# A change to a kernel

A Trainium2 kernel in Tile. Each change is traced through the code before it is run; then its result is given, and at the end why.

## The inputs

From the reference program:

~~~python
D_MODEL = 1024
BATCH = 1
SEQ = 256
DEPTH = 2
N_HEADS = 16
HEAD_DIM = D_MODEL // N_HEADS
CONV_WIDTH = 31
D_FF = ((8 * D_MODEL // 3) + 127) // 128 * 128
N_EXPERTS = 8
TOP_K = 2
Q_BLOCK = 128
EPS = 1e-6
N_A_LAYERS = (DEPTH + 1) // 2
N_B_LAYERS = DEPTH - N_A_LAYERS
N_DENSE = (DEPTH + 1) // 2
N_MOE = DEPTH // 2
FORGET_BIAS_MEAN = 2.0
DEPTH_2 = 1
HEAD_DIM_2 = 64
MIX_WIDTH = D_MODEL
ATT_HEADS = 8
GDN_HEADS = 8
ATT_WIDTH = ATT_HEADS * HEAD_DIM_2
GDN_WIDTH = GDN_HEADS * HEAD_DIM_2
MOBA_BLOCK = 256
MOBA_TOPK = 3
MOBA_QCHUNK = 32
GDN_CHUNK = 64
CONV_WIDTH_2 = 4
D_FF_2 = 4 * D_MODEL
REL_BUCKETS = 32
REL_MAX_EXACT = 16
REL_MAX_DIST = 128
IN_SIZES = [ATT_WIDTH, ATT_WIDTH, ATT_WIDTH, 3 * GDN_WIDTH, GDN_WIDTH, GDN_HEADS, GDN_HEADS]
IN_COLS = sum(IN_SIZES)
_drawn_inputs = setup_inputs
def setup_inputs(seed=0):
    out = dict(first_inputs(seed))
    for name, value in second_inputs(seed + 1).items():
        if name != "x":
            out[name + "_2"] = value
    return out
def setup_inputs(seed=0):
    import zlib
    import numpy as np
    out = dict(_drawn_inputs(seed))
    spreads = {}
    factors = {}
    for name, (base, spread) in spreads.items():
        noise = np.random.default_rng([zlib.crc32(name.encode()), seed]).standard_normal(out[name].shape)
        drawn = base * np.exp(spread * noise) if base else spread * noise
        out[name] = __import__('jax').numpy.asarray(drawn.astype(out[name].dtype))
    for name, factor in factors.items():
        out[name] = (out[name] * factor).astype(out[name].dtype)
    return out
~~~

## The kernel

This version passes the check below. Parts that the changes do not touch are left out, as marked.

~~~python
from contextlib import ExitStack
import concourse.bass as bass
import concourse.tile as tile
from concourse import mybir
from concourse._compat import with_exitstack
F32 = mybir.dt.float32
F32R = mybir.dt.float32r
I32 = mybir.dt.int32
AF = mybir.ActivationFunctionType
ALU = mybir.AluOpType
AX = mybir.AxisListType
P = 128
T = 256
D = 1024
KD = D // P
FF = 2816
FF2 = 4096
NE = 8
NH = 16
NH2 = 8
CW = 31
CPAD = CW
SPAN = CW + 1 - 4 + T
# ... lines 24 to 32 left out
    parts = []
# ... lines 34 to 57 left out
    nmain = pos
# ... lines 59 to 85 left out
_MAIN, _COLS, _LEVEL, _LV, _OH, _SEL = _const_tables()
@with_exitstack
def kernel_body(ctx: ExitStack, tc: tile.TileContext, ins: dict, out: bass.AP):
    nc = tc.nc
    pe, act, dve, pool = nc.tensor, nc.scalar, nc.vector, nc.gpsimd
    cpool = ctx.enter_context(tc.tile_pool(name="consts", bufs=1))
    wpool = ctx.enter_context(tc.tile_pool(name="wstream", bufs=4))
    apool = ctx.enter_context(tc.tile_pool(name="acts", bufs=22))
    kpool = ctx.enter_context(tc.tile_pool(name="work", bufs=2))
    spool = ctx.enter_context(tc.tile_pool(name="small", bufs=2))
    psum = ctx.enter_context(tc.tile_pool(name="psum", bufs=4, space=bass.MemoryType.PSUM))
    dpool = ctx.enter_context(tc.tile_pool(name="scratch", bufs=1, space=bass.MemoryType.DRAM))
    uid = [0]
    def nm(s):
        uid[0] += 1
        return f"{s}_{uid[0]}"
    def b4(s, dt=F32, cols=1024):
        return apool.tile([P, cols], dt, tag="b4", name=nm(s))
    def bank(s, tag="mm"):
        return psum.tile([P, 512], F32, tag=tag, name=nm(s))
    def wk(s, cols, dt=F32, rows=P):
        if cols <= 256:
            return kpool.tile([rows, cols], dt, tag="t1", name=nm(s), bufs=7)
        assert cols <= 518
        return kpool.tile([rows, cols], dt, tag="t2", name=nm(s), bufs=9)
    def sm(s, cols, rows=P, bufs=None):
        return spool.tile([rows, cols], F32, tag=s, name=nm(s), **({"bufs": bufs} if bufs else {}))
    def f(ap):
        return ap.bitcast(F32)
    def v3(t, n):
        return t.rearrange("p (a b) -> p a b", b=n)
    last_pe, last_exp = [None], [None]
    def mm(o, l, r, start, stop):
        last_pe[0] = pe.matmul(o, l, r, start=start, stop=stop, skip_group_check=True).ins
    def transpose(o, src):
        last_pe[0] = pe.transpose(o, src, ident).ins
# ... lines 122 to 125 left out
    def tt(o, a, b, op, eng=None):
        return (eng or dve).tensor_tensor(out=o, in0=a, in1=b, op=op)
    def stt(o, a, s, b, op0, op1, **kw):
        return dve.scalar_tensor_tensor(o, a, s, b, op0=op0, op1=op1, **kw)
    def ts(o, a, s1, s2, op0, op1=None, eng=None):
        if op1 is None:
            return (eng or dve).tensor_scalar(o, a, s1, None, op0=op0)
        return (eng or dve).tensor_scalar(o, a, s1, s2, op0=op0, op1=op1)
    def split(hi, lo, src, eng=None):
        return act.activation(hi, src, AF.Copy), tt(lo, src, f(hi), ALU.subtract, eng)
    nmain = _MAIN.shape[1]
    cm = cpool.tile([P, nmain + _NVEC], F32, name="cm")
    nc.sync.dma_start(cm[:, 0:P], ins["c_main"][:, 0:P])
    xs = []
    for tb in range(2):
# ... lines 141 to 147 stand in the diff
    ident = C("ident")
# ... lines 149 to 156 stand in the diff
    def late(fn):
        if anchor[0] is None:
            return fn()
        with tc.issue_after(anchor[0]):
            return fn()
# ... lines 162 to 166 left out
    def load_rest():
        nc.sync.dma_start(cm[:, P:nmain], ins["c_main"][:, P:])
# ... lines 169 to 176 left out
    RAW_BUFS, HL_BUFS, CV = 4, 6, 1024
    def wraw(ap):
        raw = wpool.tile([P, 2048], F32, tag="raw", name=nm("raw"), bufs=RAW_BUFS)
        nc.sync.dma_start(raw, ap)
        return [raw[:, c:c + CV] for c in range(0, 2048, CV)]
    def wraw_act(ap):
        raw = [b4("raw") for _ in range(2)]
# ... lines 184 to 186 left out
    def wload(ap, n, eng=None, raw=None, act_slots=False):
        raw = raw or wraw(ap)
        H, L = [], []
        for e, r in zip(eng if isinstance(eng, tuple) else (eng, eng), raw):
            if act_slots:
                hi, lo = b4("whi", F32R), b4("wlo", F32R)
            else:
                hi = wpool.tile([P, CV], F32R, tag="whi", name=nm("whi"), bufs=HL_BUFS)
                lo = wpool.tile([P, CV], F32R, tag="wlo", name=nm("wlo"), bufs=HL_BUFS)
            with ExitStack() as order:
                for i in hold:
                    order.enter_context(tc.issue_after(i))
                split(hi, lo, r, e)
            for j in range(0, CV, n):
                H.append(hi[:, j:j + n])
                L.append(lo[:, j:j + n])
        return H, L
    def wcols(w, c, eng=None):
        return wload(w[c], 256, eng)
    def wrows(w, c, eng=None):
        return wload(w[c], D, eng)
    def lin_feat(ps_, W, hT):
        for nb in range(2):
            lin_part(ps_[:, nb * T:(nb + 1) * T], W, hT, nb, range(KD))
# ... lines 211 to 214 left out
    def lin_first(tag, W, hT):
        ps_ = [bank(tag)[:, :T] for _ in range(2)]
        for ks in (range(KD // 2), range(KD // 2, KD)):
            for nb in range(2):
                lin_part(ps_[nb], W, hT, nb, ks)
        return ps_
# ... lines 221 to 226 left out
    def lin_small_mm(w, n, hT, R, scale=1.0):
        raw = wpool.tile([P, 2048], F32, tag="raw", name=nm("raw"), bufs=RAW_BUFS)
        nc.sync.dma_start(raw[:, :D], w)
        hi = wpool.tile([P, CV], F32R, tag="whi", name=nm("whi"), bufs=HL_BUFS)
        lo = wpool.tile([P, CV], F32R, tag="wlo", name=nm("wlo"), bufs=HL_BUFS)
        split(hi, lo, raw[:, :D])
        ps_ = bank("psm")
# ... lines 234 to 237 left out
    def lin_tok(ps_, W, hT, n=256):
        for tb in range(2):
# ... lines 240 to 253 left out
    def rsqrt_mean(ss, tb, scale=1.0 / D):
        vv = sm("var", 1, bufs=4)
        varop[0] = ts(vv, ss, scale, EPS, ALU.mult, ALU.add).ins
        r = sm(f"rstd{tb}", 1)
        anchor[0] = pool.tensor_tensor(out=r, in0=vv, in1=mhalf, op=ALU.pow).ins
        return r
    def square_sum(ss, src):
        j = b4("junk")
        act.activation(j[:, :src.shape[-1]], src, AF.Square, accum_out=ss)
    def hT_tiles(s):
        hi = [b4(s + "hi", F32R) for _ in range(2)]
        lo = [b4(s + "lo", F32R) for _ in range(2)]
        return hi, lo
    def hT_view(hi, lo):
        return ([v3(hi[k // 4], T)[:, k % 4, :] for k in range(KD)],
                [v3(lo[k // 4], T)[:, k % 4, :] for k in range(KD)])
    class Feed:
        def __init__(self, *gains):
            self.gains, self.views, self.wait, self.rs, self.bc = gains, None, [], [None, None], {}
            self.early, self.pre = {}, {}
            self.stats, self.stats_late = [], False
        def piece(self, tb, half, x):
            if self.views is None:
                self.views = [hT_view(*hT_tiles("h")) for _ in self.gains]
            ps_ = bank("tr", "acc")
            for i in range(4):
                transpose(ps_[:, i * P:(i + 1) * P], x[:, half * 512 + i * P:half * 512 + (i + 1) * P])
            self.convert(0, tb, half, ps_)
            self.wait += [(g, tb, half, ps_) for g in range(1, len(self.gains))]
            if half == 1:
# ... lines 284 to 289 stand in the diff
                square_sum(ss[:, tb:tb + 1], x)
            self.set_rs(self.rsqrt2(ss, 1.0 / D))
        def rsqrt2(self, ss, scale):
            vv, r = sm("var2", 2), sm("rstd2", 2)
            varop[0] = ts(vv, ss, scale, EPS, ALU.mult, ALU.add).ins
# ... lines 295 to 298 left out
        def convert(self, g, tb, half, ps_):
            hi, lo = self.views[g]
            o = slice(tb * P, (tb + 1) * P)
            parts = [(half * 4 + i, ps_[:, i * P:(i + 1) * P]) for i in range(4)]
            for k, src in parts:
                h = act.activation(hi[k][:, o], src, AF.Copy, scale=self.gains[g](k))
            for k, src in parts:
                l = stt(lo[k][:, o], src, self.gains[g](k), f(hi[k][:, o]), ALU.mult, ALU.subtract)
            if g == 0 and tb and half:
                hold[:] = [h.ins, l.ins]
        def load(self):
            self.pre, self.early = {key: w() for key, w in self.early.items()}, {}
# ... lines 311 to 336 stand in the diff
            self.wait = []
        def stat(self, tb, x):
            ss = sm("ss", 1, bufs=4)
            square_sum(ss, x)
            self.rs[tb] = rsqrt_mean(ss, tb)
        def R(self, scale=1.0):
            if scale not in self.bc:
                if "ps" not in self.bc:
                    self.bc["ps"] = bank("rb")
                    for tb in range(2):
                        mm(self.bc["ps"][:, tb * P:(tb + 1) * P], self.rs[tb].to_broadcast([P, P]), ident, True, True)
                t = kpool.tile([P, T], F32, tag="R", name=nm("R"), bufs=2)
                act.activation(t, self.bc["ps"][:, :T], AF.Copy, scale=scale)
                self.bc[scale] = t
            return self.bc[scale]
        def R2(self, scale=1.0):
# ... lines 353 to 359 stand in the diff
        def quarter(tb, nh):
            s, c = slice(tb * P, (tb + 1) * P), slice(nh * 512, (nh + 1) * 512)
            for i in range(2):
                mm3(acc[tb][nh], (kt[i][0][:, s], kt[i][1][:, s]), (W[0][i][:, c], W[1][i][:, c]),
                    first and i == 0, i == 1)
        def give_after(q, t):
            with ExitStack() as order:
                if give and taken.get(t):
# ... lines 368 to 381 stand in the diff
        new = [b4("x") for _ in range(2)]
        def take(tb, nh):
            c = slice(nh * 512, (nh + 1) * 512)
            return tt(new[tb][:, c], acc[tb][nh], x[tb][:, c], ALU.add).ins
        return new, (take, lambda tb, nh: nxt.piece(tb, nh, new[tb]))
    def add_normed(acc, g, x, nxt):
        new = [b4("x") for _ in range(2)]
        mg = [b4("mg") for _ in range(2)]
        ss = [sm(f"pss{tb}", 2) for tb in range(2)]
        def take(tb, nh):
            c = slice(nh * 512, (nh + 1) * 512)
            square_sum(ss[tb][:, nh:nh + 1], acc[tb][nh])
            if nh == 0:
                ts(ss[tb][:, 0:1], ss[tb][:, 0:1], 1.0 / D, EPS, ALU.mult, ALU.add)
            else:
                sv, r = sm("psv", 1), sm(f"rstdp{tb}", 1)
                stt(sv, ss[tb][:, 1:2], 1.0 / D, ss[tb][:, 0:1], ALU.mult, ALU.add)
                pool.tensor_tensor(out=r, in0=sv, in1=mhalf, op=ALU.pow)
            tt(mg[tb][:, c], acc[tb][nh], g[:, c], ALU.mult)
            if nh == 0:
                return
            for h in range(2):
                c = slice(h * 512, (h + 1) * 512)
                stt(new[tb][:, c], mg[tb][:, c], r, x[tb][:, c], ALU.mult, ALU.add)
                if not nxt:
                    (nc.sync if h else nc.scalar).dma_start(out[tb * P:(tb + 1) * P, c], new[tb][:, c])
            if nxt and tb:
                for q in ((0, 0), (1, 0), (0, 1), (1, 1)):
                    nxt.piece(*q, new[q[0]])
        return new, (take, None)
    rsel = []
    def row_sel():
        if not rsel:
            rsel.append(cpool.tile([P, 16], F32R, name="rsel"))
# ... lines 416 to 428 left out
        act.activation(e, ab, AF.Exp, scale=-1.0)
# ... lines 430 to 479 left out
    def rows_all(acc, W, hT, done, nxt, ahead=(), begin=0):
# ... lines 481 to 490 left out
    def conv_block(x, feed, nxt):
        hT = feed.views[0]
        w_in = ins["conv_w_in"]
        us = [b4("u", cols=2 * (CPAD + T)) for _ in range(4)]
        uv = []
# ... lines 496 to 500 left out
        cv = [v3(co[c // 4], T)[:, c % 4, :] for c in range(8)]
# ... lines 502 to 505 left out
        def shift(cb, scr, two):
            U = [v3(b4("ush")[:, :2 * SPAN], SPAN) for _ in range(2)] if two else [v3(
                wpool.tile([P, 2048], F32, tag="raw", name=nm("ush"), bufs=RAW_BUFS)[:, :4 * SPAN], SPAN)]
# ... lines 509 to 515 left out
            shifted[cb] = [t[:, g, :] for t in U for g in range(n)]
        def taps_pe(cb):
            pc = bank("pc")
            S, U = v3(diag[cb], 32), shifted[cb]
# ... lines 520 to 522 left out
            return pc[:, :T]
        def project(i):
            return [feed.take(("in", 4 * j + i), lambda: wcols(w_in, 4 * j + i, dve)) for j in range(2)]
        def stationaries(i):
            for cb in (2 * i, 2 * i + 1):
# ... lines 528 to 538 stand in the diff
                shift(cb, scr, i == 2)
            stationaries(i)
        pm = bank("pm", "acc")
        sig = [None]
        def first_taps(cb):
            act.activation(cv[cb], taps_pe(cb), AF.Identity, bias=V("conv_b_dw", cb))
        def mean_part(cb):
# ... lines 546 to 554 stand in the diff
                for cb in range(2):
                    first_taps(cb)
            gate_pair(i, ps_)
        with tc.issue_after(sig[0]):
            act.activation(warm, C("eps"), AF.Silu)
# ... lines 560 to 563 left out
        first_taps(3)
        pst = [[bank("pv", "acc") for _ in range(2)] for _ in range(2)]
        one = C("ones")[:, 0:1]
        def total(w, src, first, last):
            for tb in range(2):
# ... lines 569 to 575 stand in the diff
        pc = taps_pe(4)
        mean_part(2)
        mean_part(3)
        act.activation(m4, pm[:, :T], AF.Copy, scale=-1.0 / 512)
        center(4, pc)
        pc = taps_pe(5)
        for g in range(2):
            c, q = co[0][:, g * 512:(g + 1) * 512], sq[0][:, g * 512:(g + 1) * 512]
            tt(v3(c, T), v3(c, T), m4[:, None, :].to_broadcast([P, 2, T]), ALU.add)
            act.activation(q, c, AF.Square)
            tt(q[:, :T], q[:, :T], q[:, T:], ALU.add)
        center(5, pc)
        ahead = [wload(None, D, dve, raws[0])]
        pc = taps_pe(6)
        for cb in (4, 5):
# ... lines 591 to 603 left out
    def conv_tail(x, cv, pst, ahead, raw, nxt):
# ... lines 605 to 608 left out
        for tb in range(2):
            ts(nmean[:, tb:tb + 1], pst[0][tb][:, 0:1], -1.0 / D, None, ALU.mult)
        tt(msq, nmean, nmean, ALU.mult)
        ts(msq, msq, -EPS, None, ALU.add)
        for tb in range(2):
            varop[0] = stt(var[:, tb:tb + 1], pst[1][tb][:, 0:1], 1.0 / D, msq[:, tb:tb + 1], ALU.mult, ALU.subtract).ins
        anchor[0] = pool.tensor_tensor(out=rr, in0=var, in1=mhalf.to_broadcast([P, 2]), op=ALU.pow).ins
        tt(shift_, nmean, rr, ALU.mult)
        for i, c in enumerate((rr, shift_)):
            for tb in range(2):
                mm(pr[:, i * T + tb * P:i * T + (tb + 1) * P], c[:, tb:tb + 1].to_broadcast([P, P]), ident, True, True)
        hi, lo = hT_tiles("c")
# ... lines 621 to 629 stand in the diff
        bo = bc4("bo", "conv_b_out")
        for tb in range(2):
            t = b4("xb")
            tt(t, x[tb], bo, ALU.add)
            xb.append(t)
        cT = hT_view(hi, lo)
        acc = new_acc()
        new, done = add_residual(acc, xb, nxt)
        with tc.issue_after(anchor[0]):
            rows_all(acc, lambda i: wload(ins["conv_w_out"][i], D, None, raw if i == 1 else None), cT, done, nxt, ahead)
        return new
    def ffn_block(x, feed, nxt):
        hT = feed.views[0]
        wg, wu, wd = ins["ffn_w_gate"], ins["ffn_w_up"], ins["ffn_w_down"]
        acc = new_acc()
        n = FF // 256
        new, done = add_residual(acc, x, nxt)
        pend = None
        def down(c, kt):
            W = wrows(wd, c)
            if nxt and c == n - 1:
                nxt.load()
            if c < n - 1:
                lin_rows(acc, W, kt, c == 0)
# ... lines 654 to 664 stand in the diff
            hi = wk("fhi", 512, F32R)
            lo = wk("flo", 512, F32R)
            split(hi, lo, sg)
            if pend:
                down(*pend)
            pend = (c, [(hi[:, j * T:(j + 1) * T], lo[:, j * T:(j + 1) * T]) for j in range(2)])
        down(*pend)
# ... lines 672 to 698 left out
    def att_values(hp, probs, vtok, ohi, olo):
        po = bank("po", "acc")
        pTs = []
        for j in range(2):
            pt = bank("pt")
# ... lines 704 to 714 left out
    def forget_block(x, feed, nxt):
        hkv, hq = feed.views
        w_kvf = ins["w_kvf"]
        wq = ins["w_q"]
        vt = [b4("v") for _ in range(2)]
        kTt = [b4("kT") for _ in range(2)]
# ... lines 721 to 728 left out
        pend = {}
# ... lines 730 to 742 left out
        def forget_gates(nls):
# ... lines 744 to 748 left out
            act.activation(nlc[:, P:], pc[:, P:384], AF.Copy)
            for r in (slice(32, 64), slice(96, 128)):
                tt(nlc[r, P:], pc[r, P:384], f(nlc[r, P:]), ALU.subtract)
            pool.tensor_copy(nlc[:, 0:P], f(nlc[:, P:T]))
        def add_bias(o, h):
            s = slice(h % 2 * 64, h % 2 * 64 + 64)
            mm(o, row_sel()[s, h:h + 1].to_broadcast([64, P]), nlc[s], True, False)
        def values(hp):
# ... lines 757 to 764 stand in the diff
            lin_feat(ps_, wcols(wq, i), hq)
            tt(v3(half(qTt, i), T), v3(ps_, T), feed.R2(0.125), ALU.mult)
        def v_chunk(i):
            ps_ = bank("pv")
            lin_tok(ps_, wcols(w_kvf, 4 + i), hkv)
            for tb in range(2):
                act.activation(vt[tb][:, i * 256:(i + 1) * 256], ps_[:, tb * 256:(tb + 1) * 256], AF.Copy,
                               scale=feed.rs[tb])
        def scores(hp):
            c = slice(hp % 2 * T, (hp % 2 + 1) * T)
            pend[hp] = att_scores(hp, half(qTt, hp // 2)[:, c], half(kTt, hp // 2)[:, c], add_bias,
# ... lines 776 to 784 left out
        acc = new_acc()
        new, done = add_residual(acc, x, nxt)
        rows_all(acc, lambda i: wrows(ins["w_o"], i), oT, done, nxt)
        return new
    NCH = FF // 256
    moe_gu, moe_d = ins["moe_w_gu"], ins["moe_w_down"]
    class RouteFeed(Feed):
        def __init__(self):
            super().__init__()
            self.rw = sm("rw", KD * NE, bufs=1)
            late(lambda: pool.dma_start(self.rw, ins["router_w"]))
            p0 = nmain + _VPOS["ffn_norm"] + KD
            tt(v3(self.rw, NE), v3(self.rw, NE), cm[:, p0:p0 + KD][:, :, None].to_broadcast([P, KD, NE]), ALU.mult, pool)
            self.xh, self.xl = [], []
# ... lines 799 to 830 stand in the diff
        lg = sm("lg", 16, bufs=1)
        sel = sm("sel", 16, bufs=1)
        m8 = sm("m8", 16, bufs=1)
        for tb in range(2):
            c = slice(tb * NE, (tb + 1) * NE)
            with tc.issue_after(varop[0]):
                stt(lg[:, c], feed.pl[:, c], rs[tb], rbias, ALU.mult, ALU.add)
            dve.max(out=m8[:, c], in_=lg[:, c])
        a = v3(lg, NE)[:, :, None, :].to_broadcast([P, 2, NE, NE])
        b = v3(lg, NE)[:, :, :, None].to_broadcast([P, 2, NE, NE])
        gt_, eq_ = wk("rk_gt", 128), wk("rk_eq", 128)
        g4, e4 = [t.rearrange("p (t a b) -> p t a b", t=2, a=NE) for t in (gt_, eq_)]
# ... lines 843 to 862 left out
        def gather(G, n, hi, lo):
            per = 512 // n
            for b in range(KD // per):
                ps_ = bank("xg")
                parts = [(b * per + i, ps_[:, i * n:(i + 1) * n]) for i in range(per)]
# ... lines 868 to 873 left out
                for k, o in parts:
                    stt(lo[k], o, ffn_gain(k), f(hi[k]), ALU.mult, ALU.subtract)
        def scatter_mat(G, GT, r, ps_):
            for tb in range(2):
                pe.transpose(ps_[:, tb * P:(tb + 1) * P], f(G[tb]), ident)
            for tb in range(2):
                mm(ps_[:, 256:257], f(G[tb]), rs[tb], tb == 0, tb == 1)
            act.activation(GT, ps_[:, :T], AF.Copy)
            act.activation(r, ps_[:, 256:257], AF.Copy)
        def gated(sg, pgu, r):
            act.activation(sg, pgu[:, 0:256], AF.Silu, scale=r)
            stt(sg, pgu[:, 256:512], r, sg, ALU.mult, ALU.mult)
        def scatter(acc, yhi, ylo, GT, gate, bk, after=None):
# ... lines 887 to 902 stand in the diff
            mm(pn[:, 0:NE], C("ones"), sel[:, NE:16], False, True)
            cnt = sm("cnt", NE, bufs=1)
            dve.tensor_copy(cnt, pn[:, 0:NE])
            cmax = sm("cmax", 1, bufs=1)
            dve.tensor_reduce(out=cmax, in_=cnt, axis=AX.X, op=MX)
            cint = spool.tile([P, 1], I32, tag="cint", name="cint", bufs=1)
            dve.tensor_copy(cint, cmax)
            def run():
                most = nc.values_load(cint[0:1, 0:1], min_val=0, max_val=T, skip_runtime_bounds_check_because=
                                      "a count of at most 256 tokens, used in a comparison only")
                with tc.If(most > P):
                    pk = sm("pk", 32, bufs=1)
                    pk3 = v3(pk, 4)
# ... lines 916 to 920 left out
                    g2, xh, xl, wh, wl, mt = [b4("ov", F32R) for _ in range(6)]
                    wr, sg = b4("ovw"), b4("ovs")[:, 0:256]
# ... lines 923 to 930 left out
                    with tc.For_i(0, NE) as ev:
# ... lines 932 to 936 left out
                        def half(w, c, h):
                            if w is moe_gu:
                                src = w[bass.ds(ev, 1)].rearrange("e c h p n -> (e c h) p n")[2 * c + h // 2]
                            else:
                                src = w[bass.ds(ev, 1)].rearrange("e c p n -> (e c) p n")[c]
                            h = h % 2
                            nc.sync.dma_start(wr, src[:, h * 1024:(h + 1) * 1024])
                            split(wh, wl, wr)
                        for c in range(NCH):
# ... lines 946 to 954 left out
                            for j in range(2):
                                half(moe_d, c, j)
                                s = slice(j * P, (j + 1) * P)
                                for nh in range(2):
                                    cc = slice(nh * 512, (nh + 1) * 512)
# ... lines 960 to 964 left out
        def start(e):
            if e % 2 == 0:
                jobs["G"] = one_hots(e)
                hi, lo = [[b4("xg", F32R) for _ in range(2)] for _ in range(2)]
                jobs["pair"] = [[t[k // 4][:, (k % 4) * 256:(k % 4 + 1) * 256] for k in range(KD)] for t in (hi, lo)]
                gather(jobs["G"], 256, *jobs["pair"])
            o = slice((e % 2) * P, (e % 2 + 1) * P)
            J = dict(xg=[[t[:, o] for t in h] for h in jobs["pair"]], r=sm("rse", 1, bufs=3),
                     GT=kpool.tile([P, T], F32R, tag="gt", name=nm("GT"), bufs=2),
                     acc=[bank("acc", "acc") for _ in range(2)])
            scatter_mat([t[:, o] for t in jobs["G"]], J["GT"], J["r"], bank("gt"))
            jobs[e] = J
# ... lines 977 to 996 stand in the diff
        pend = None
        start(0)
        for e in range(NE):
            for c in range(NCH):
                J = jobs[e]
                pgu = bank("pgu")
                for m in range(2):
                    W = feed.take((m, e, c), lambda: wload(moe_gu[e][c][m], 512))
                    for j in range(4):
                        k = 4 * m + j
                        mm3(pgu, (J["xg"][0][k], J["xg"][1][k]), (W[0][j], W[1][j]), k == 0, k == KD - 1)
                    if m == 0 and pend:
# ... lines 1009 to 1015 stand in the diff
                    ov = overflow()
                    nm1, den = sm("nm1", 2, bufs=1), sm("den", 2, bufs=1)
                    ex, gates = sm("ex", 16, bufs=1), sm("gates", 16, bufs=1)
                    for tb in range(2):
                        cc = slice(tb * NE, (tb + 1) * NE)
                        ts(nm1[:, tb:tb + 1], m8[:, tb * NE:tb * NE + 1], -1.0, None, ALU.mult)
                        act.activation(ex[:, cc], lg[:, cc], AF.Exp, bias=nm1[:, tb:tb + 1])
                        stt(gates[:, cc], ex[:, cc], 1.0, sel[:, cc], ALU.mult, ALU.mult, accum_out=den[:, tb:tb + 1])
                    dve.reciprocal(out=den, in_=den)
                    for tb in range(2):
                        cc = slice(tb * NE, (tb + 1) * NE)
                        ts(gates[:, cc], gates[:, cc], den[:, tb:tb + 1], None, ALU.mult)
                if (e, c) == (0, 3):
                    ov()
                if e == NE - 1 and c in (1, 4, 7):
# ... lines 1031 to 1040 stand in the diff
            g12 = sm("g12", KD, bufs=1)
            p1_, p2_ = nmain + _VPOS["final_norm"], nmain + _VPOS["pre_mix_norm_2"]
            tt(g12, cm[:, p1_:p1_ + KD], cm[:, p2_:p2_ + KD], ALU.mult, pool)
            super().__init__(lambda k: g12[:, k:k + 1])
            self.xg, self.stats_late = [b4("xgain") for _ in range(2)], True
        def all_stats(self):
            s1, s2, q = [sm(f"fs{i}", 2) for i in range(3)]
            for tb, x in self.stats:
                square_sum(s1[:, tb:tb + 1], x)
                tt(self.xg[tb], x, gfin[0], ALU.mult)
            self.r1 = self.rsqrt2(s1, 1.0 / D)
            for tb in range(2):
                square_sum(s2[:, tb:tb + 1], self.xg[tb])
# ... lines 1054 to 1062 left out
    def mixer_block(x, feed, nxt):
        hT = feed.views[0]
# ... lines 1065 to 1069 left out
        def chunk(i):
            return feed.take(("w", i), lambda: wcols(w, i, dve))
        qkv = [b4("qkv") for _ in range(3)]
        zs = b4("zs")
        aq, ak, av = b4("aq"), b4("ak"), b4("av")
        def gdn_chunk(i):
# ... lines 1076 to 1081 left out
            for c in range(2):
                cb = 2 * i + c
                o = qkv[i // 2][:, ((i % 2) * 2 + c) * T:((i % 2) * 2 + c + 1) * T]
                ts(o, p3_[:, c, 0:T], V("conv_w_2", cb), None, ALU.mult)
                for j in range(1, 4):
                    stt(o, p3_[:, c, j:j + T], V("conv_w_2", j * 12 + cb), o, ALU.mult, ALU.add)
        def silu(i):
            return act.activation(qkv[i], qkv[i], AF.Silu)
        def gate_chunk(i):
            ps_ = bank("pz")
            lin_feat(ps_, chunk(12 + i), hT)
            z = zs[:, i * 512:(i + 1) * 512]
            tt(v3(z, T), v3(ps_, T), feed.R2(), ALU.mult)
# ... lines 1095 to 1100 stand in the diff
        def qk_out(m, i, ps_):
            tt(v3((aq, ak)[m][:, i * 512:(i + 1) * 512], T), v3(ps_, T), feed.R2(1.0 if m else 0.125), ALU.mult)
        def v_chunk(i):
            ps_ = bank("pav")
            lin_tok(ps_, chunk(4 + i), hT)
            for tb in range(2):
                act.activation(av[:, tb * 512 + i * 256:tb * 512 + (i + 1) * 256], ps_[:, tb * 256:(tb + 1) * 256], AF.Copy,
                               scale=feed.rs[tb])
# ... lines 1109 to 1112 left out
        pend = []
        def att_probs(hp):
            pend.append((hp, att_scores(hp, aq[:, hp * T:(hp + 1) * T], ak[:, hp * T:(hp + 1) * T], None, mask_of)))
        def att_out():
            h_, pr = pend.pop(0)
            o = slice(h_ * T, (h_ + 1) * T)
            att_values(h_, pr, [av[:, 0:512], av[:, 512:1024]], ohi[0][:, o], olo[0][:, o])
        def seq(*steps):
            for s_ in steps:
                with tc.issue_after(last_pe[0]):
                    s_()
        first = [qk_mm(0, 0)]
        seq(lambda: first.append(qk_mm(1, 0)))
# ... lines 1126 to 1132 stand in the diff
        pab = bank("pab")
        for tb in range(2):
            pe.transpose(pab[:, tb * 16:(tb + 1) * 16], abT[:16, tb * P:(tb + 1) * P], ident[0:16, 0:16])
        ya = sm("ya", 16, bufs=1)
        beta = sm("beta", 16, bufs=1)
        pab3 = v3(pab[:, :32], 16)
        tt(v3(ya, 8), pab3[:, :, 0:8], dtb[:, None, :].to_broadcast([P, 2, 8]), ALU.add)
        act.activation(v3(beta, 8), pab3[:, :, 8:16], AF.Sigmoid)
# ... lines 1141 to 1144 left out
        stt(v3(gg, 8), v3(gg, 8), -1.0, ea[:, None, :].to_broadcast([P, 2, 8]), ALU.mult, ALU.mult)
        seq(lambda: gdn_chunk(2), lambda: att_probs(0), lambda: v_chunk(0))
        x = feed.base()
        pg = bank("pgc")
        for tb in range(2):
# ... lines 1150 to 1234 left out
        W, V_, WX = b4("Wi"), b4("Vi"), b4("Wx")
# ... lines 1236 to 1311 left out
        acc = [[bank("acc", "acc") for _ in range(2)], None]
# ... lines 1313 to 1331 left out
        acc[1] = [bank("acc", "acc") for _ in range(2)]
# ... lines 1333 to 1421 left out
    def mlp_block(x, feed, nxt):
        hT = feed.views[0]
        gp = bc4("gpost", "post_mlp_norm_2")
        wu, wd = ins["w_up_2"], ins["w_down_2"]
        acc = new_acc()
        n = FF2 // 256
        new, done = add_normed(acc, gp, x, nxt)
        pend = None
        def down(c, kt):
            W = wrows(wd, c)
            if nxt and c == n - 1:
                nxt.load()
            if c < n - 1:
                lin_rows(acc, W, kt, c == 0)
            else:
                finish(acc, W, kt, False, done)
        for c in range(n):
# ... lines 1439 to 1443 left out
            else:
                pu = bank("pu")
                lin_feat(pu, Wu, hT)
                stt(v3(rl, T), v3(pu, T), 0.0, feed.R2(), MX, ALU.mult)
            tt(rl, rl, rl, ALU.mult, pool)
            hi = wk("fhi", 512, F32R)
            lo = wk("flo", 512, F32R)
            split(hi, lo, rl)
            if pend:
                down(*pend)
            pend = (c, [(hi[:, j * T:(j + 1) * T], lo[:, j * T:(j + 1) * T]) for j in range(2)])
        down(*pend)
        return new
    def feed_of(st):
        fd = {"A": lambda: Feed(gain_of("mix_norm")), "B": lambda: Feed(gain_of("ffn_norm")),
              "C": lambda: Feed(gain_of("kv_norm"), gain_of("mix_norm", KD)), "D": RouteFeed,
              "F": FinalFeed, "G": lambda: Feed(gain_of("pre_mlp_norm_2"))}[st]()
        if st == "A":
            fd.early = {("in", 0): lambda: wcols(ins["conv_w_in"], 0)}
        elif st == "D":
            for i, (m, c) in enumerate(MOE_EARLY):
                ap, n = (moe_d[0][c], D) if m == 2 else (moe_gu[0][c][m], 512)
                key = ("d" if m == 2 else m, 0, c)
                if i < MOE_HL:
                    fd.early[key] = lambda ap=ap, n=n: wload(ap, n)
                else:
                    def later(ap=ap, n=n):
                        raw = wraw_act(ap)
                        return lambda: wload(None, n, None, raw)
                    fd.early[key] = later
        else:
            for key, w, c in {"B": (("g", "ffn_w_gate", 0), ("u", "ffn_w_up", 0)), "C": (("k", "w_kvf", 0),),
                              "F": (("w", "w_in_2", 0),), "G": (("u", "w_up_2", 0),)}[st]:
                fd.early[key, c] = lambda w=w, c=c: wload(ins[w][c], 256, None, None, fd.soon)
        fd.soon = st == "G"
        return fd
    blocks = [("A", conv_block), ("B", ffn_block), ("C", forget_block), ("D", moe_block), ("F", mixer_block),
              ("G", mlp_block)]
# ... lines 1482 to 1494 stand in the diff
for _n, _k in _VECS:
    _VPOS[_n] = _NVEC
    _NVEC += _k
_ROWS = ["conv_b_out", "final_norm", "post_mix_norm_2", "post_mlp_norm_2"]
_SMALL = {"b_f": (0, 16), "router_b": (16, 8), "dt_bias_2": (24, 8), "A_log_2": (32, 8)}
def _lay_out(inputs):
    import numpy as np
    g = {k: np.asarray(v) for k, v in inputs.items()}
    def cols(w):
        lead, n = w.shape[:-2], w.shape[-1] // 256
        w = w.reshape(lead + (KD, P, n, 256))
# ... lines 1506 to 1528 left out
    feeds = dict(
# ... lines 1530 to 1532 left out
        conv_w_in=cols(g["conv_w_in"][0]), w_q=cols(g["w_q"][0]), ffn_w_gate=cols(g["ffn_w_gate"][0]),
# ... lines 1534 to 1555 left out
~~~

## The check

Each version is built for the chip and then run in the instruction-level simulator with its race detector on. The run must end, and the outputs must be finite and agree with the reference within bounds. A version can fail by a data race, a semaphore race, a deadlock, NaN or inf, wrong values, a read of memory that it has not written, or a refusal by the build. The simulator fills memory that was never written with NaN and refuses most reads of bytes that still belong to an earlier tile. Tile gives a tile its slot at its first write; tiles of one tag take their slots in the order in which the code first writes them, while other ready work may be reordered; a deadlock over slots is found when the kernel is built.

## Change 1, to the kernel above

~~~diff
--- before.py
+++ after.py
@@ -141,7 +141,7 @@
         t = b4("x")
         nc.sync.dma_start(t, ins["x"][tb * P:(tb + 1) * P, :])
         xs.append(t)
-    nc.sync.dma_start(cm[:, nmain:], ins["vecs"])
+    nc.scalar.dma_start(cm[:, nmain:], ins["vecs"])
     def C(name):
         a, b = _COLS[name]
         return cm[:, a:b]
@@ -149,8 +149,6 @@
     def V(name, i):
         p0 = nmain + _VPOS[name] + i
         return cm[:, p0:p0 + 1]
-    def dw(j, c):
-        return V("conv_w_dw", j * KD + c)
     def bcast_load(t, ap1, n):
         pool.dma_start(t, bass.AP(tensor=ap1.tensor, offset=ap1.offset, ap=[[0, P], [1, n]]))
     anchor, varop, hold = [None], [None], []
@@ -284,6 +282,9 @@
                 self.stats.append((tb, x))
                 if tb and not self.stats_late:
                     self.all_stats()
+        def R_late(self):
+            with tc.issue_after(last_pe[0]):
+                return self.R()
         def all_stats(self):
             ss = sm("ss2", 2)
             for tb, x in self.stats:
@@ -311,26 +312,6 @@
         def take(self, key, make):
             w = self.pre.pop(key, make)
             return w() if callable(w) else w
-        def whole(self, x):
-            ss = [sm("ss", 1, bufs=4) for _ in range(2)]
-            for tb in range(2):
-                square_sum(ss[tb], x[tb])
-            xn = [b4("xn") for _ in range(2)]
-            for tb in range(2):
-                r = rsqrt_mean(ss[tb], tb)
-                ts(xn[tb], x[tb], r, None, ALU.mult)
-            self.views = [hT_view(*hT_tiles("h"))]
-            hi, lo = self.views[0]
-            for k in range(KD):
-                if k % 2 == 0:
-                    ps_ = bank("tr", "acc")
-                o = ps_[:, (k % 2) * T:(k % 2 + 1) * T]
-                for tb in range(2):
-                    pe.transpose(o[:, tb * P:(tb + 1) * P], xn[tb][:, k * P:(k + 1) * P], ident)
-                act.activation(hi[k], o, AF.Copy, scale=self.gains[0](k))
-                if k % 2 == 1:
-                    for j, q in ((k - 1, ps_[:, :T]), (k, o)):
-                        stt(lo[j], q, self.gains[0](j), f(hi[j]), ALU.mult, ALU.subtract)
         def rest(self):
             for w in self.wait:
                 self.convert(*w)
@@ -353,7 +334,7 @@
             return self.R(scale)[:, None, :].to_broadcast([P, 2, T])
     def gain_of(name, off=0):
         return lambda k: V(name, off + k)
-    QUARTERS = [(tb, nh) for tb in range(2) for nh in range(2)]
+    QUARTERS = [(tb, nh) for nh in range(2) for tb in range(2)]
     def finish(acc, W, kt, first, done):
         take, give = done
         taken = {}
@@ -368,14 +349,15 @@
                     order.enter_context(tc.issue_after(taken[t]))
                 if give:
                     give(*q)
-        for n, q in enumerate(QUARTERS):
+        for n, q in enumerate(QUARTERS if give else sorted(QUARTERS)):
             with tc.issue_after(last_pe[0]):
                 quarter(*q)
             taken[q] = take(*q)
-            if n == 2:
-                with tc.issue_after(last_pe[0]):
-                    give_after((0, 0), (1, 0))
-        for q in QUARTERS[1:]:
+            if give and n == 2:
+                for g in QUARTERS[:2]:
+                    with tc.issue_after(last_pe[0]):
+                        give_after(g, q)
+        for q in QUARTERS[2:]:
             with tc.issue_after(last_pe[0]):
                 give_after(q, (1, 1))
     def add_residual(acc, x, nxt):
@@ -528,11 +510,16 @@
                 diag[cb] = b4("diag")
                 tt(v3(diag[cb], 32), eye, w4[:, cb * 32:(cb + 1) * 32][:, :, None].to_broadcast([P, 32, 32]), ALU.mult)
         def gate_pair(i, ps_):
+            pas, pgs = ps_[0] if i == 0 else [ps_[0][:, c * T:(c + 1) * T] for c in range(2)], ps_[1]
+            if i == 0:
+                feed.R_late()
             for c in range(2):
                 cb = 2 * i + c
-                sg = kpool.tile([P, T], F32, tag="R", name=nm("sg"), bufs=2)
-                sig[0] = act.activation(sg, ps_[1][:, c * T:(c + 1) * T], AF.Sigmoid, bias=V("conv_b_in", 8 + cb)).ins
-                stt(uv[cb][:, CPAD:], ps_[0][:, c * T:(c + 1) * T], V("conv_b_in", cb), sg, ALU.add, ALU.mult)
+                sg, up = wk("sg", T), wk("up", T)
+                tt(sg, pgs[:, c * T:(c + 1) * T], feed.R(), ALU.mult)
+                sig[0] = act.activation(sg, sg, AF.Sigmoid, bias=V("conv_b_in", 8 + cb)).ins
+                tt(up, pas[c], feed.R(), ALU.mult)
+                stt(uv[cb][:, CPAD:], up, V("conv_b_in", cb), sg, ALU.add, ALU.mult)
             scr = dpool.tile([P, 2 * (CPAD + T)], F32, name=f"uscr{i}")
             pool.dma_start(scr, us[i])
             for cb in (2 * i, 2 * i + 1):
@@ -546,9 +533,13 @@
             mm(pm[:, :T], C("ones"), cv[cb], cb == 0, cb == 3)
         W = project(0)
         for i in range(4):
-            ps_ = [bank("pa"), bank("pg")]
-            for j in range(2):
-                lin_feat(ps_[j], W[j], hT)
+            if i == 0:
+                ps_ = [lin_first("pa", W[0], hT), bank("pg")]
+                lin_feat(ps_[1], W[1], hT)
+            else:
+                ps_ = [bank("pa"), bank("pg")]
+                for j in range(2):
+                    lin_feat(ps_[j], W[j], hT)
             if i < 3:
                 W = project(i + 1)
             if i == 1:
@@ -569,7 +560,7 @@
                 mm(pst[w][tb][:, 0:1], src[:, tb * P:(tb + 1) * P], one, first, last)
         sq = [b4("sq") for _ in range(2)]
         sv = [v3(sq[c // 4], T)[:, c % 4, :] for c in range(8)]
-        m4 = kpool.tile([P, T], F32, tag="R", name=nm("m4"), bufs=2)
+        m4 = wk("m4", T)
         def center(cb, pc):
             stt(cv[cb], pc, V("conv_b_dw", cb), m4, ALU.add, ALU.add)
             return act.activation(sv[cb], cv[cb], AF.Square)
@@ -621,9 +612,11 @@
         for cb in range(8):
             tt(cv[cb], cv[cb], pr[:, :T], ALU.mult)
             tt(cv[cb], cv[cb], pr[:, T:], ALU.add)
-            act.activation(cv[cb], cv[cb], AF.Silu, scale=V("conv_ln_g", cb), bias=V("conv_ln_b", cb))
             o = slice(cb % 4 * T, (cb % 4 + 1) * T)
-            h_, l_ = split(hi[cb // 4][:, o], lo[cb // 4][:, o], cv[cb])
+            sb = dict(scale=V("conv_ln_g", cb), bias=V("conv_ln_b", cb))
+            h_ = act.activation(hi[cb // 4][:, o], cv[cb], AF.Silu, **sb)
+            act.activation(cv[cb], cv[cb], AF.Silu, **sb)
+            l_ = tt(lo[cb // 4][:, o], cv[cb], f(hi[cb // 4][:, o]), ALU.subtract)
             if cb == 3:
                 hold[:] = [h_.ins, l_.ins]
         xb = []
@@ -654,11 +647,21 @@
             else:
                 finish(acc, W, kt, False, done)
         for c in range(n):
-            pg, pu = bank("pg"), bank("pu")
-            lin_feat(pg, feed.take(("g", c), lambda: wcols(wg, c)), hT)
+            sg, su = wk("fsg", 512), wk("fsu", 512)
+            W = feed.take(("g", c), lambda: wcols(wg, c))
+            if c == 0:
+                pgs = lin_first("pg", W, hT)
+            else:
+                pg = bank("pg")
+                lin_feat(pg, W, hT)
+            pu = bank("pu")
             lin_feat(pu, feed.take(("u", c), lambda: wcols(wu, c)), hT)
-            sg, su = wk("fsg", 512), wk("fsu", 512)
-            tt(v3(sg, T), v3(pg, T), feed.R2(), ALU.mult)
+            if c == 0:
+                feed.R_late()
+                for nb in range(2):
+                    tt(sg[:, nb * T:(nb + 1) * T], pgs[nb], feed.R(), ALU.mult)
+            else:
+                tt(v3(sg, T), v3(pg, T), feed.R2(), ALU.mult)
             act.activation(sg, sg, AF.Silu)
             tt(v3(su, T), v3(pu, T), feed.R2(), ALU.mult)
             tt(sg, sg, su, ALU.mult)
@@ -757,8 +760,13 @@
             att_values(hp, pend.pop(hp), vt, oT[0][hp], oT[1][hp])
         half = lambda t, i: t[i // 2][:, (i % 2) * 512:(i % 2 + 1) * 512]
         def k_chunk(i):
+            W = feed.take(("k", i), lambda: wcols(w_kvf, i))
+            if i == 0:
+                for nb, ps_ in enumerate(lin_first("pk", W, hkv)):
+                    tt(half(kTt, i)[:, nb * T:(nb + 1) * T], ps_, feed.R_late(), ALU.mult)
+                return
             ps_ = bank("pk")
-            lin_feat(ps_, feed.take(("k", i), lambda: wcols(w_kvf, i)), hkv)
+            lin_feat(ps_, W, hkv)
             tt(v3(half(kTt, i), T), v3(ps_, T), feed.R2(), ALU.mult)
         def q_chunk(i):
             ps_ = bank("pq")
@@ -799,32 +807,28 @@
             self.pl = None
         def piece(self, tb, half, x):
             if self.pl is None:
-                self.pl, self.xt = bank("pl"), []
+                self.pl, self.xt = bank("pl"), {}
             ps_ = bank("tr", "acc")
             for i in range(4):
-                tr = pe.transpose(ps_[:, i * P:(i + 1) * P], x[:, half * 512 + i * P:half * 512 + (i + 1) * P], ident)
-            last_pe[0] = tr.ins
-            xt = wk("rt", 512)
+                transpose(ps_[:, i * P:(i + 1) * P], x[:, half * 512 + i * P:half * 512 + (i + 1) * P])
+            xt = self.xt[tb, half] = wk("rt", 512)
             act.activation(xt, ps_, AF.Copy)
-            self.xt.append(xt)
+            if half == 0:
+                self.xh.append(b4("xh", F32R))
+                self.xl.append(b4("xl", F32R))
             if half == 1:
                 self.stat(tb, x)
-            else:
-                self.xh.append(b4("xh", F32R))
-                self.xl.append(b4("xl", F32R))
             c = slice(half * 512, (half + 1) * 512)
             split(self.xh[tb][:, c], self.xl[tb][:, c], x[:, c])
-            def logits(j):
+            def logits(t, h):
                 for i in range(4):
-                    k = j % 2 * 4 + i
-                    mm(self.pl[:, j // 2 * NE:(j // 2 + 1) * NE], self.xt[j][:, i * P:(i + 1) * P],
+                    k = h * 4 + i
+                    mm(self.pl[:, t * NE:(t + 1) * NE], self.xt[t, h][:, i * P:(i + 1) * P],
                        self.rw[:, k * NE:(k + 1) * NE], k == 0, k == KD - 1)
-            if (tb, half) == (1, 0):
-                logits(0)
             if (tb, half) == (1, 1):
-                with tc.issue_after(tr.ins):
-                    for j in range(1, 4):
-                        logits(j)
+                with tc.issue_after(last_pe[0]):
+                    for q in sorted(self.xt):
+                        logits(*q)
     def moe_block(x, feed, nxt):
         rs, hhi, hlo = feed.rs, feed.xh, feed.xl
         rbias = bc_small("router_b")
@@ -887,16 +891,18 @@
             for nh in range(2):
                 cc = slice(nh * 512, (nh + 1) * 512)
                 split(yhi[:, cc], ylo[:, cc], acc[nh])
-            for tb in range(2):
-                s = slice(tb * P, (tb + 1) * P)
-                for nh in range(2):
-                    cc = slice(nh * 512, (nh + 1) * 512)
+            for nh in range(2):
+                cc = slice(nh * 512, (nh + 1) * 512)
+                for tb in range(2):
+                    s = slice(tb * P, (tb + 1) * P)
                     ps_ = bk()
                     mm(ps_, GT[:, s], yhi[:, cc], True, False)
                     mm(ps_, GT[:, s], ylo[:, cc], False, True)
-                    stt(x[tb][:, cc], ps_, gate(tb), x[tb][:, cc], ALU.mult, ALU.add)
-                    if after:
-                        after(tb, nh, x[tb])
+                    varop[0] = stt(x[tb][:, cc], ps_, gate(tb), x[tb][:, cc], ALU.mult, ALU.add).ins
+            if after:
+                for q in QUARTERS:
+                    with tc.issue_after(varop[0]):
+                        after(*q, x[q[0]])
         def overflow():
             pn = bank("cnt")
             mm(pn[:, 0:NE], C("ones"), sel[:, 0:NE], True, False)
@@ -977,20 +983,21 @@
         def transposes(p):
             pt = bank("mpt")
             for j in range(2):
-                pe.transpose(pt[:, j * P:(j + 1) * P], p["sg"][:, j * P:(j + 1) * P], ident)
+                transpose(pt[:, j * P:(j + 1) * P], p["sg"][:, j * P:(j + 1) * P])
             p["hi"], p["lo"] = wk("mhi", 256, F32R), wk("mlo", 256, F32R)
             split(p["hi"], p["lo"], pt[:, :256])
-        def down(p):
+        def down(p, nhs=range(2)):
             e, c = p["e"], p["c"]
             J = jobs[e]
-            Wd = feed.take(("d", e, c), lambda: wrows(moe_d[e], c))
-            for nh in range(2):
+            Wd = p.get("W") or feed.take(("d", e, c), lambda: wrows(moe_d[e], c))
+            p["W"] = Wd
+            for nh in nhs:
                 for j in range(2):
                     s = slice(j * P, (j + 1) * P)
                     cc = slice(nh * 512, (nh + 1) * 512)
                     mm3(J["acc"][nh], (p["hi"][:, s], p["lo"][:, s]), (Wd[0][j][:, cc], Wd[1][j][:, cc]),
                         c == 0 and j == 0, c == NCH - 1 and j == 1)
-            if c == NCH - 1:
+            if c == NCH - 1 and 1 in nhs:
                 scatter(J["acc"], b4("yhi", F32R), b4("ylo", F32R), J["GT"],
                         lambda tb: gates[:, tb * NE + e:tb * NE + e + 1], lambda: bank("scat"),
                         nxt.piece if nxt and e == NE - 1 else None)
@@ -1009,7 +1016,11 @@
                         transposes(pend)
                 sg = wk("msg", 256)
                 gated(sg, pgu, J["r"])
-                if pend:
+                if pend and (e, c) == (NE - 1, NCH - 1):
+                    with tc.issue_after(last_pe[0]):
+                        down(pend, (0,))
+                    before = pend
+                elif pend:
                     down(pend)
                 pend = dict(e=e, c=c, sg=sg)
                 if (e, c) == (0, 0):
@@ -1031,10 +1042,14 @@
                     mixer_consts(c // 3)
                 if c == NCH // 2 and e + 1 < NE:
                     start(e + 1)
-        transposes(pend)
+        with tc.issue_after(last_pe[0]):
+            transposes(pend)
+        with tc.issue_after(last_pe[0]):
+            down(before, (1,))
         if nxt:
             nxt.load()
-        down(pend)
+        with tc.issue_after(last_pe[0]):
+            down(pend)
         return x
     class FinalFeed(Feed):
         def __init__(self):
@@ -1095,6 +1110,8 @@
         def qk_chunk(m, i):
             qk_out(m, i, qk_mm(m, i))
         def qk_mm(m, i):
+            if (m, i) == (0, 0):
+                return lin_first("paq", chunk(0), hT)
             ps_ = bank("paq")
             lin_feat(ps_, chunk(2 * m + i), hT)
             return ps_
@@ -1126,7 +1143,8 @@
         feed.all_stats()
         seq(lambda: first.append(lin_small_mm(ins["w_ab_2"], 16, hT, feed.R)), feed.R)
         abT = lin_small_out(*first[2])
-        qk_out(0, 0, first[0])
+        for nb in range(2):
+            tt(aq[:, nb * T:(nb + 1) * T], first[0][nb], feed.R(0.125), ALU.mult)
         qk_out(1, 0, first[1])
         dtb = bc_small("dt_bias_2")
         alog = bc_small("A_log_2")
@@ -1482,13 +1500,15 @@
     x, feed = xs, feed_of("A")
     feed.load()
     load_rest()
-    feed.whole(x)
+    for nh in range(2):
+        for tb in range(2):
+            feed.piece(tb, nh, x[tb])
     for i, (st, fn) in enumerate(blocks):
         nxt = feed_of(blocks[i + 1][0]) if i + 1 < len(blocks) else None
         x = fn(x, feed, nxt)
         feed = nxt
 _VECS = [("mix_norm", 16), ("ffn_norm", 16), ("conv_b_in", 16), ("conv_b_dw", 8), ("conv_ln_g", 8), ("conv_ln_b", 8),
-         ("kv_norm", 8), ("final_norm", 8), ("pre_mix_norm_2", 8), ("pre_mlp_norm_2", 8), ("conv_w_dw", 248), ("conv_w_2", 48),
+         ("kv_norm", 8), ("final_norm", 8), ("pre_mix_norm_2", 8), ("pre_mlp_norm_2", 8), ("conv_w_2", 48),
          ("gdn_norm_w_2", 1)]
 _VPOS = {}
 _NVEC = 0
~~~

### Trace

1. The hunks in order:
   - The `vecs` load moves to `nc.scalar`; `dw`, `whole` and the `conv_w_dw` entry of `_VECS` go.
   - `R_late` is added.
   - `QUARTERS` becomes nh-major; `finish` gives two pieces after its third quarter.
   - `gate_pair` scales by `feed.R()`, with `sg`, `up` and `m4` from `wk`. Conv chunk 0 uses `lin_first`.
   - `conv_tail` runs Silu twice, into `hi` and into `cv`.
   - `ffn_block`, `k_chunk(0)` and `qk_mm(0, 0)` use `lin_first`.
   - `RouteFeed.piece` keys `xt` by (tb, half) and does all logits at the last piece.
   - `scatter` and the last MoE `down` are reordered.
   - The mixer reads `first[0]` as two banks.
   - The start calls `feed.piece` four times.

2. Bank budget. `bank(s, tag="mm")` takes the name first, so `bank("pa")`, `bank("pg")`, `bank("psm")` and `bank("rb")` all carry tag "mm". The pool has `bufs=4`, and the printed tags are "mm" and "acc". The Trainium skill gives 8 PSUM banks per partition, so the two tags use them all. `lin_first(tag, ...)` calls `bank(tag)` with the name only, so it takes two "mm" slots where `lin_feat` took one.

3. Removed names. Are `dw` or `V("conv_w_dw", ...)` still read? No printed line does. The later `_VPOS` values follow from the shorter list, and `nmain + _NVEC` sizes `cm` from it. How `vecs` is laid out stands in a left-out line.

4. Start. Pieces go (0,0), (1,0), (0,1), (1,1). Each takes an "acc" bank, transposes four blocks and converts into `views[0]`. Feed "A" has one gain, so nothing joins `wait`. The stats append at half 1, and `all_stats` runs at tb=1. `cm[:, nmain:]` on the Activation queue is a tracked write before `convert` reads its gain. This closes.

5. `finish`, with give. n=0 does (0,0), n=1 does (1,0), n=2 does (0,1). Then pieces (0,0) and (1,0) are issued behind `taken[(0,1)]`. Can their "tr" banks get slots? Four "acc" slots hold the quarters; takes (0,0) and (1,0) have read two of them, so two come free. Quarter (1,1) already owns its bank. `QUARTERS[2:]` then gives (0,1) and (1,1) after the last take. Feed "C" keeps four "tr" banks in `wait`, which is exactly four slots. Each piece reads the half of `new` that its own take wrote. Without give, `sorted(QUARTERS)` restores (0,0), (0,1), (1,0), (1,1). No fault here.

6. Conv chunk 0. "mm" first writes run `pa`, `pa`, `pg`, then `rb` from `R_late`: four slots. `rb` feeds the Copy into tag "R", after which `tt(sg, ...)` and `tt(up, ...)` free the three. Four live banks fit. At i=1, `pa` and `pg` are allocated beside `pc` banks that are read by `first_taps`, after chunk 0 was consumed.

7. FFN chunk 0: `pgs` two, `pu` one, `rb` one: four again. The tts on `pgs` release two. `k_chunk(0)` has two plus `rb`: three. Both fit.

8. `conv_tail`: `hi` is Silu rounded to F32R and `cv` is the same Silu in fp32, written after `hi` has read the old `cv`. `lo` is their difference, so hi + lo is unchanged. Closed.

9. `RouteFeed`. `xt` tiles come from "t2" with nine slots; four stay live until the logits. `sorted(self.xt)` gives (0,0), (0,1), (1,0), (1,1), so each column group starts at k=0 and ends at k=7 without another group's start in between. `xh[tb]` is appended at half 0 in tb order, which holds under the new piece order.

10. MoE tail. `before` is the pending chunk 9 at (7, 10). Its nh 0 runs first with `p["W"]` stored, nh 1 after `transposes`. c is then 9, so no scatter. `down(pend)` with the full range scatters at c=10, and the pieces follow the last `stt`. Accumulation into `J["acc"][1]` stays in order. Fine.

11. Mixer start, the remaining `lin_first`. Printed lines in order: `first = [qk_mm(0, 0)]`, now two "mm" banks; `seq(lambda: first.append(qk_mm(1, 0)))`, a third; `feed.all_stats()`; then `seq(lambda: first.append(lin_small_mm(ins["w_ab_2"], 16, hT, feed.R)), feed.R)`. Inside `lin_small_mm`, `ps_ = bank("psm")` is the fourth. Then `feed.R` runs `self.bc["ps"] = bank("rb")`, a fifth first write. Before the change the count was 1 + 1 + 1 + 1 = 4.

12. Can one of the four be released before `rb` is written?
   - `first[0]` is read by `tt(aq[...], first[0][nb], feed.R(0.125), ALU.mult)`.
   - `first[1]` is read by `qk_out`, which uses `feed.R2(1.0)`.
   - Both operands come from the Copy out of `bc["ps"]`, so these three banks wait on `rb`.
   - `psm` is read by `lin_small_out(*first[2])`. Its body and the return of `lin_small_mm` are left out, but `lin_small_mm` is handed `feed.R` and a `scale`, so its result is evidently scaled by R too.

13. Could `rb` be written earlier? `feed.R` needs `self.rs`, set through `all_stats`, which stands after the three `paq` banks were written; `FinalFeed` has `stats_late` True, so the pieces do not call it. The Python order fixes first writes within the tag: paq, paq, paq, psm, rb. Could `rb` take another tag? `R` is printed and names none; an override in the left-out `FinalFeed` lines is not indicated.

14. The cycle: the matmul into `rb` waits for a slot; the slots wait for readers on VectorE; those readers wait for the R tile; the R tile waits for `rb`. Reordering other ready work frees nothing, since every holder's reader depends on R.

15. Weighing. Steps 3 to 10 close on the printed lines. The fault of steps 11 to 14 does not depend on timing: five "mm" banks are wanted where four exist, and it would be met while the kernel is scheduled, before any simulation. The one doubt is whether the left-out `lin_small_out` empties `psm` without R. The forecast is a deadlock over PSUM slots at the mixer's first chunks.

Verdict before the run: it deadlocks (chance of passing: 12 in 100).

### Result

The version deadlocked.

~~~text
DeadlockException: Deadlock detected!
Tile rb_2673_13091 (needed by I-13092, InstMatmult from kernel.py::119) is waiting for a slot of tag 'mm' of pool 'psum' (bufs=4); all of that tag's slots are held by paq_2649_12926, paq_2650_12927, paq_2651_12976, psm_2672_13066.
Tile whi_2735_13432 (needed by I-13434, InstActivation from kernel.py::135) is waiting for a slot of tag 'whi' of pool 'wstream' (bufs=6); all of that tag's slots are held by whi_2690_13140, whi_2692_13144, whi_2705_13238, whi_2707_13242, whi_2723_13343, whi_2725_13347.
Tile raw_2785_13775 (needed by I-13776, InstDMACopy from kernel.py::178) is waiting for a slot of tag 'raw' of pool 'wstream' (bufs=4); all of that tag's slots are held by raw_2734_13430, raw_2745_13509, raw_2759_13597, raw_2774_13695.
If the tiles on a line above must be live at the same time, raise bufs= for their tag or give some of them another tag.
  line 1572, in kernel: with _tile.TileContext(nc) as tc:
~~~

## Trying a fix

Steps 11 to 14 found this fault. The first message line has `rb_2673` waiting for tag 'mm' (bufs=4), held by `paq_2649`, `paq_2650`, `paq_2651` and `psm_2672`. A repair can move a holder: the mixer's two `lin_first` banks can take "acc" without touching other blocks.

~~~diff
--- before.py
+++ after.py
@@ -211,6 +211,6 @@
             mm3(o, (W[0][k][:, nb * P:(nb + 1) * P], W[1][k][:, nb * P:(nb + 1) * P]), (hT[0][k], hT[1][k]),
                 k == 0, k == KD - 1)
-    def lin_first(tag, W, hT):
-        ps_ = [bank(tag)[:, :T] for _ in range(2)]
+    def lin_first(tag, W, hT, slots="mm"):
+        ps_ = [bank(tag, slots)[:, :T] for _ in range(2)]
         for ks in (range(KD // 2), range(KD // 2, KD)):
             for nb in range(2):
@@ -1112,5 +1112,5 @@
         def qk_mm(m, i):
             if (m, i) == (0, 0):
-                return lin_first("paq", chunk(0), hT)
+                return lin_first("paq", chunk(0), hT, "acc")
             ps_ = bank("paq")
             lin_feat(ps_, chunk(2 * m + i), hT)
~~~

Tag "mm" then holds one `paq`, `psm` and `rb`: three of four. The two "acc" banks follow the feed's "tr" banks, whose converts do not need R and free slots before `hT` is complete. The readers into `aq` release them before `po` from `att_values` needs `aq`. The remaining risks are an "acc" bank held by a left-out line of the mixer or `FinalFeed`, and a later fault that the deadlock hid. Both seem less likely than a pass. Chance of passing: 83 in 100.

The patched version passed the check.

The run confirms that the patched build orders without the deadlock and passes the simulator; the patched version was not run on a chip. The patch cures the fault: the mixer keeps the two banks of `lin_first`, in another tag. That the left-out mixer lines leave room in "acc" was a guess until the run.

## Why change 1 failed

The rule comes from the check: a tile gets its slot at its first write, and waits while every slot of its tag is held. A wait is fatal when each holder's reader needs the waiting tile.

Before the change `qk_mm(0, 0)` took one bank, so `rb` was the fourth first write and fitted exactly. That exact fit was the protection, and the second bank of `lin_first` used it up. The lines on the SBUF tags are likely the queue behind this cycle.

On a chip. The build stops while the instructions are being ordered, so no program exists and nothing reaches a chip.

The trace in hindsight. The forecast was right. Steps 11 and 12 decided it: the recount of 1 + 1 + 1 + 1 against 2 + 1 + 1 + 1 holds, and the holders are those that the message prints.

Steps 3, 12 and 13 rested in part on left-out lines: the `vecs` layout, `lin_small_out`, and the rest of `FinalFeed`. So step 15 said too much when it had steps 3 to 10 close on the printed lines: step 3 had itself left the `vecs` layout open. The message bears out what steps 12 and 13 took from them, since `psm` still held its slot and `rb` had tag 'mm'. The pass of the patched version supports steps 3 to 10, whose hunks it keeps, but it tests none of them alone.

To carry over. When a helper starts returning two tiles of a tag instead of one, look at each call site for a tile of that tag that the readers of the others need. Count that tile, and the earlier ones that cannot be released before it is written, against `bufs`.
